# A change to a kernel

A Trainium2 kernel in Tile. Each change is traced through the code before it is run; then its result is given, and at the end why.

## The inputs

From the reference program:

~~~python
D_MODEL = 2048
BATCH = 1
SEQ = 256
DEPTH = 2
D_FF = 4 * D_MODEL
NORM_EPS = 1e-6
MLA_HEADS = 8
MLA_Q_RANK = 512
MLA_KV_RANK = 512
MLA_NOPE_DIM = 128
MLA_ROPE_DIM = 64
MLA_V_DIM = 128
ROPE_THETA = 10000.0
Q_BLOCK = 128
MOBA_HEADS = 8
MOBA_HEAD_DIM = 128
MOBA_BLOCK = 256
MOBA_TOPK = 3
MOBA_Q_CHUNK = 16
DIL_WINDOWS = (128, 512, 2048)
DIL_RATES = (1, 4, 16)
N_DIL = 3
DIL_HEADS_PER_GROUP = 4
DIL_HEAD_DIM = 128
SWA_Q_HEADS = 16
SWA_KV_HEADS = 2
SWA_HEAD_DIM = 64
SWA_WINDOW = 128
BAND = 128
EVEN_IN = MLA_Q_RANK + MLA_KV_RANK + MLA_ROPE_DIM + 3 * MOBA_HEADS * MOBA_HEAD_DIM
EVEN_OUT = MLA_HEADS * MLA_V_DIM + MOBA_HEADS * MOBA_HEAD_DIM
ODD_IN = 3 * N_DIL * DIL_HEADS_PER_GROUP * DIL_HEAD_DIM + (SWA_Q_HEADS + 2 * SWA_KV_HEADS) * SWA_HEAD_DIM
ODD_OUT = DIL_HEADS_PER_GROUP * DIL_HEAD_DIM + SWA_Q_HEADS * SWA_HEAD_DIM
kernel_name = "hybrid_mla_moba_dilated_swa_trunk"
_drawn_inputs = setup_inputs
def setup_inputs(seed: int = 0) -> dict:
    key = jax.random.key(seed)
    ks = jax.random.split(key, 15)
    n_even = (DEPTH + 1) // 2
    n_odd = DEPTH // 2
    f32 = jnp.float32
    def w(k, shape, fan_in):
        return jax.random.normal(k, shape, f32) * fan_in ** -0.5
    def gain(k, shape):
        return 1.0 + 0.05 * jax.random.normal(k, shape, f32)
    return {
        "x": jax.random.normal(ks[0], (BATCH, SEQ, D_MODEL), f32),
        "attn_norm": gain(ks[1], (DEPTH, D_MODEL)),
        "mlp_norm": gain(ks[2], (DEPTH, D_MODEL)),
        "w_up": w(ks[3], (DEPTH, D_MODEL, D_FF), D_MODEL),
        "w_down": w(ks[4], (DEPTH, D_FF, D_MODEL), D_FF),
        "ev_w_in": w(ks[5], (n_even, D_MODEL, EVEN_IN), D_MODEL),
        "ev_q_norm": gain(ks[6], (n_even, MLA_Q_RANK)),
        "ev_w_uq": w(ks[7], (n_even, MLA_Q_RANK, MLA_HEADS * (MLA_NOPE_DIM + MLA_ROPE_DIM)), MLA_Q_RANK),
        "ev_kv_norm": gain(ks[8], (n_even, MLA_KV_RANK)),
        "ev_w_ukv": w(ks[9], (n_even, MLA_KV_RANK, MLA_HEADS * (MLA_NOPE_DIM + MLA_V_DIM)), MLA_KV_RANK),
        "ev_w_out": w(ks[10], (n_even, EVEN_OUT, D_MODEL), EVEN_OUT),
        "od_w_in": w(ks[11], (n_odd, D_MODEL, ODD_IN), D_MODEL),
        "od_sinks": 0.5 * jax.random.normal(ks[12], (n_odd, SWA_Q_HEADS), f32),
        "od_w_out": w(ks[13], (n_odd, ODD_OUT, D_MODEL), ODD_OUT),
        "final_norm": gain(ks[14], (D_MODEL,)),
    }
def setup_inputs(seed=0):
    import zlib
    import numpy as np
    out = dict(_drawn_inputs(seed))
    spreads = {}
    factors = {'ev_q_norm': 8.0, 'ev_kv_norm': 5.621, 'od_sinks': 10.608}
    for name, (base, spread) in spreads.items():
        noise = np.random.default_rng([zlib.crc32(name.encode()), seed]).standard_normal(out[name].shape)
        drawn = base * np.exp(spread * noise) if base else spread * noise
        out[name] = __import__('jax').numpy.asarray(drawn.astype(out[name].dtype))
    for name, factor in factors.items():
        out[name] = (out[name] * factor).astype(out[name].dtype)
    return out
~~~

## The kernel

This version passes the check below. Parts that the changes do not touch are left out, as marked.

~~~python
import math
from contextlib import ExitStack
import numpy as np
import concourse.bass as bass
import concourse.tile as tile
from concourse import mybir
# ... lines 7 to 12 stand in the diff
P = 128
T = 256
D = 2048
KT = D // P
FF = 8192
# ... lines 18 to 26 stand in the diff
    def __init__(self, budget):
# ... lines 28 to 46 stand in the diff
            while job in self.jobs and job[1] <= self.t:
                if job[2] and used and used + job[2] > self.budget:
                    break
                used += job[2]
                self.step(job)
        self.t += 1
# ... lines 53 to 67 stand in the diff
    tmp = ctx.enter_context(tc.tile_pool(name="tmp", bufs=1))
    psum = ctx.enter_context(tc.tile_pool(name="psum", bufs=1, space=bass.MemoryType.PSUM))
# ... lines 70 to 75 stand in the diff
    mm = nc.tensor.matmul
    def f32(ap):
        return ap.bitcast(F32)
    def side():
        return psum.tile([P, 2, 512], F32, name="side", bufs=2)
    def temp():
        return tmp.tile([P, 2, T], F32, name="t", bufs=3)
    def split_into(dst, src, scale=1.0):
# ... lines 84 to 121 stand in the diff
        if b == 0:
            act(acc, xT[b], AF.Square)
        else:
            t = temp()
            act(t, xT[b], AF.Square)
# ... lines 127 to 129 left out
    def sum_squares(acc, ms, size):
        ps = side()
        for tok in range(2):
            mm(ps[:, 0, tok:tok + 1], acc[:, 0, tok * P:(tok + 1) * P], ones[:, 0:1], start=True, stop=True)
        nc.vector.tensor_scalar(ms, ps[:, 0, 0:2], 1.0 / size, EPS, op0=OP.mult, op1=OP.add)
    def broadcast(r, rB):
        ps = side()
        for tok in range(2):
# ... lines 138 to 147 stand in the diff
        else:
            nc.gpsimd.tensor_tensor(r, ms, mhalf, op=OP.pow)
        st["r"] = r
        yield 1, 0.3
        rB = res.tile([P, T], F32, name="rB", bufs=2)
# ... lines 153 to 161 stand in the diff
        if b == 7:
            start_norm(power)
    def x_done(b, g0, power):
        if b == 0:
            new_phase()
        jobs.spawn(x_job(b, g0, power), keys=[("xs", st["n"], b)])
        jobs.step(jobs.owner[("xs", st["n"], b)])
# ... lines 169 to 181 stand in the diff
        return res_
    def evac(ps, dst, scale=None, rB=None):
        t = temp()
        act(t, ps[:, :, T:], AF.Copy, scale=1.0 if scale is None else scale)
        o = dst if rB is None else t
        if scale is None:
            tt(o, ps[:, :, 0:T], t, op=OP.add)
        else:
            stt(o, ps[:, :, 0:T], scale, t, op0=OP.mult, op1=OP.add)
        if rB is not None:
            tt(dst, t, rB[:, None, :].to_broadcast([P, 2, T]), op=OP.mult)
    def scores(pairs, dist, cs, u):
        ps = side()
# ... lines 195 to 209 left out
    def normalise(u, rl):
        for h in range(2):
            nc.vector.tensor_scalar(u[:, h, 0:P], u[:, h, 0:P], rl[:, 0, h:h + 1], None, op0=OP.mult)
            nc.vector.tensor_scalar(u[:, h, P:], u[:, h, P:], rl[:, 1, h:h + 1], None, op0=OP.mult)
    def transpose_p(u, pT):
        ps = side()
        for h in range(2):
            for i in range(3):
# ... lines 218 to 223 stand in the diff
        scores(pairs, dist, cs, u)
        neg_max(u, nm)
        if sink is not None:
            nsk = sink.unsqueeze(1).to_broadcast([P, 2, 2])
            tt(nm, nm, nsk, op=OP.min)
# ... lines 229 to 232 left out
        if sink is not None:
            act(e, e, AF.Exp)
        yield 1, 0
        if sink is not None:
            tt(l, l, e, op=OP.add)
# ... lines 238 to 247 stand in the diff
            o = ps[:, 0, (h % n) * T:(h % n + 1) * T]
            mm(o, v(h, 0), pT[:, h, 0:T], start=(n == 2 or h == 0), stop=False)
            mm(o[:, P:T], v(h, 1), pT[:, h, T:3 * P], start=False, stop=(n == 2 or h == 1))
        split_into(dst, ps[:, 0, 0:n * T].rearrange("p (n t) -> p n t", t=T))
        for k in keys:
            jobs.done.add(k)
    stream = []
# ... lines 255 to 265 stand in the diff
        ps = block.ps
        w = P if block.kind == "K" else T
        hi = hi.rearrange("p (k c) -> p k c", c=w)
        lo = lo.rearrange("p (k c) -> p k c", c=w)
        for n, kt in enumerate(block.chunks[i][1]):
            first = block.count == 0
            block.count += 1
            last = block.count == block.total
            m = block.mov(kt)
            if block.kind == "N":
                for tok in range(2):
                    o = ps[:, tok, 0:T]
                    xh, xl = m[:, tok * P:(tok + 1) * P], m[:, T + tok * P:T + (tok + 1) * P]
# ... lines 279 to 289 left out
        if block.count == block.total:
            block.done(ps)
    def even_mixer():
        g_attn, g_mlp = 0, 32
        pool_ctx = ExitStack()
        E = {}
# ... lines 296 to 301 stand in the diff
            nc.gpsimd.dma_start(dist, c_dist[:, 0:2])
            E["kA"] = pool.tile([P, T], F32, name="kA")
# ... lines 304 to 333 stand in the diff
            rB = tmp.tile([P, T], F32, name="lrB", bufs=1)
            broadcast(r, rB)
            for b in range(2):
                lat = E[name, b]
                for j in range(2):
# ... lines 339 to 341 left out
                ls = E[name, "s", b] = pool.tile([P, 2, 2 * T], F32R, name=f"{name}s{b}")
                split_into(ls, lat)
            jobs.done.add(name)
        def lat_mov(name):
            def m(kt):
# ... lines 347 to 372 stand in the diff
                mm(ps[:, 0, j * T:(j + 1) * T], perm, src[:, j], start=True, stop=True)
            b = temp()
            cosB = E["rope"][:, 0:1].to_broadcast([P, n, T])
            sinB = E["rope"][:, 1:2].to_broadcast([P, n, T])
            tt(b[:, 0:n], ps[:, 0, 0:n * T].rearrange("p (n t) -> p n t", t=T), sinB, op=OP.mult)
# ... lines 378 to 380 left out
        def kpe_done(ps):
# ... lines 382 to 387 left out
            def job():
                rotate(kp, 1, [(slice(0, 64), E["kA"][0:64].unsqueeze(1)),
                               (slice(64, 128), E["kB"][64:128].unsqueeze(1))])
                jobs.done.add("kpe")
# ... lines 392 to 398 stand in the diff
        def dst(i):
            if oT[i] is None:
                oT[i] = E["pool"].tile([P, 2, 2 * T], F32R, name=f"oT{i}")
            return oT[i]
        def moba(pr):
# ... lines 404 to 424 stand in the diff
                    Block("N", w_chunks(ev_w_in, c0 + 2048, kk), mov, dv)]
        uq = ev_w_uq.rearrange("(k p) (h c) -> p k h c", p=P, c=192)
        ukv = ev_w_ukv.rearrange("(k p) (h c) -> p k h c", p=P, c=256)
        kl = list(range(4))
        def cut(view, h0, n, a, b):
            def load(raw):
                rv = raw.rearrange("p (k h c) -> p k h c", h=n, c=b - a)
                for h in range(n):
                    nc.sync.dma_start(rv[:, :, h], view[:, :, h0 + h, a:b])
            return [(load, kl)]
        def mla_rope(r):
            def done(ps):
                qp = E["qp", r] = E["pool"].tile([P, 2, T], F32, name="qp", bufs=2)
                evac(ps, qp, scale=sc_a)
                def job():
                    rotate(qp, 2, [(slice(0, 128), qp)])
                    jobs.done.add(("qp", r))
                    yield 1, 0
                jobs.spawn(job(), keys=[("qp", r)], delay=2, pe=0.9)
            return Block("T", cut(uq, 4 * r, 4, 128, 192), lat_mov("latq"), done)
# ... lines 445 to 466 stand in the diff
        B = [b for pr in range(4) for b in moba(pr)]
        A = [mla(pr) for pr in range(4)]
        A = [mla_rope(0)] + A[0] + A[1] + [mla_rope(1)] + A[2] + A[3]
        for i, b in enumerate(B):
            add(b)
            if 1 <= i < 11 and A:
                add(A.pop(0))
                if i >= 7 and A:
                    add(A.pop(0))
        assert not A
        def o_mov(kt):
# ... lines 478 to 484 stand in the diff
                tt(xT[b], ps[:, :, 0:T], xT[b], op=OP.add)
                tt(xT[b], ps[:, :, T:], xT[b], op=OP.add)
                x_done(b, g0, 1)
            return f
        blocks = [Block("T", chunks(b * T), mov, done(b)) for b in range(8)]
# ... lines 490 to 496 left out
    def odd_mixer():
        g_mlp = 48
        n0 = 3
        pool_ctx = ExitStack()
        E = {}
        mov = xs_of(n0)
        kk = list(range(KT))
        def open_pool():
            pool = E["pool"] = pool_ctx.enter_context(tc.tile_pool(name="odd", bufs=1, reuse_waits="tile"))
            dist = E["dist"] = pool.tile([P, 4, 3 * P], F32, name="odist")
# ... lines 507 to 518 left out
        oD = [None] * 8
# ... lines 520 to 537 left out
        def swa(i):
            view = od_w_in.rearrange("(k p) c -> p k c", p=P)
            chunks = []
            for a in range(0, KT, 4):
                def load(raw, a=a):
                    rv = raw.rearrange("p (k v c) -> p k v c", v=2, c=P)
                    for v in range(2):
# ... lines 545 to 562 stand in the diff
                evac(ps, q, scale=0.125, rB=st["rB"])
                need("skv")
                for h in range(2):
                    j = 2 * i + h
                    oD[j] = E["pool"].tile([P, 1, 2 * T], F32R, name=f"oD{j}")
# ... lines 568 to 577 stand in the diff
        sc = 128.0 ** -0.5
        def dil(sp):
            S = {"n": 0}
            blocks = []
            def tile_(name, shape, bufs):
                return E["pool"].tile(shape, F32, name=name, bufs=bufs)
            def dq(g):
                def done(ps):
                    if g == 0:
                        S["mg"] = tile_("mg", [P, 2, 2, 3], 2)
                    S["q", g] = tile_("dqk", [P, 2, T], 4)
                    evac(ps, S["q", g], scale=sc, rB=st["rB"])
                return done
            def dk(g):
                def done(ps):
                    k = S["k", g] = tile_("dqk", [P, 2, T], 4)
                    evac(ps, k, rB=st["rB"])
                    jobs.spawn(score_job(g), keys=[("ds", sp, g)], delay=2, pe=1.3)
                    if g == 2:
                        jobs.spawn(soft_job(), keys=[("dp", sp)], delay=3)
# ... lines 598 to 627 left out
            def dv(g):
                def done(ps):
                    v = S["v", g] = tile_("qd", [P, 2, T], 4)
                    for tok in range(2):
                        act(v[:, tok], ps[:, tok, 0:T], AF.Copy, scale=st["r"][:, tok:tok + 1])
                    if g == 2:
                        jobs.spawn(pv_job(), keys=[("oc", sp)], delay=1, pe=2.6)
                return done
# ... lines 636 to 663 left out
                def load(raw, a=a):
                    rv = raw.rearrange("p (k c) -> p k c", c=T)
                    for v in range(2):
                        r0 = 512 + 512 * v + 64 * a
                        nc.sync.dma_start(rv[64 * v:64 * v + 64],
                                          od_w_out[r0:r0 + 256].rearrange("(k p) c -> p k c", p=64)[:, :, c0:c0 + T])
# ... lines 670 to 679 left out
    def mlp(layer, last):
        n0 = 2 + 2 * layer
        mov = xs_of(n0)
        g_next = 16
        pool_ctx = ExitStack()
        E = {}
        def open_pool():
            E["pool"] = pool_ctx.enter_context(tc.tile_pool(name=f"mlp{layer}", bufs=1, reuse_waits="tile"))
            if last:
                fn = E["fn"] = E["pool"].tile([P, D], F32, name="fn")
                nc.gpsimd.dma_start(fn, final_norm.unsqueeze(0).to_broadcast([P, D]))
        NGRP = 2
        W = FF // NGRP
# ... lines 693 to 696 left out
            def f(ps):
                r = E["pool"].tile([P, 2, T], F32, name="hr", bufs=3)
                t = temp()
                act(t, ps[:, :, T:], AF.Copy)
                tt(t, ps[:, :, 0:T], t, op=OP.add)
                stt(r, t, 0.0, t, op0=OP.max, op1=OP.mult)
                def job():
                    h = hs[grp, b] = E["pool"].tile([P, 2, 2 * T], F32R, name=f"h{b}")
                    split_into(h, r)
                    jobs.done.add(("h", layer, grp, b))
                    yield 1, 0
                jobs.spawn(job(), keys=[("h", layer, grp, b)], delay=1)
            return f
        def down_done(grp, b):
            def f(ps):
# ... lines 712 to 715 left out
                rB = E.setdefault("rB", st["rB"])
# ... lines 717 to 724 left out
        for grp in range(NGRP):
            for b in range(nb):
                add(Block("T", w_chunks(up, grp * W + b * T, list(range(KT))), mov, up_done(grp, b)))
            def h_mov(kt, grp=grp):
                need(("h", layer, grp, kt // 2))
                return hs[grp, kt // 2][:, kt % 2]
            wd = down[grp * W:(grp + 1) * W]
            for b in range(8):
                add(Block("T", w_chunks(wd, b * T, list(range(W // P))), h_mov, down_done(grp, b)))
        return open_pool, pool_ctx.close
# ... lines 735 to 753 stand in the diff
        jobs.step(jobs.jobs[-1])
    def finish():
        ms = tmp.tile([P, 2], F32, name="ms", bufs=2)
        sum_squares(st["acc"], ms, D)
        r = res.tile([P, 2], F32, name="r", bufs=2)
# ... lines 759 to 843 stand in the diff
_INS = ["x", "attn_norm", "mlp_norm", "w_up", "w_down", "ev_w_in", "ev_q_norm", "ev_w_uq", "ev_kv_norm",
# ... lines 845 to 854 stand in the diff
    cos, sin = np.cos(ang), np.sin(ang)
    rope = np.stack([np.concatenate([cos] * 4), np.concatenate([-sin, sin] * 2)], 1).astype(np.float32)
    q, k = np.arange(P)[:, None], np.arange(P)[None, :]
    d = np.concatenate([q - k, P + q - k, q - k], 1)
    ok = [d >= 0, d >= 0, (d >= 0) & (d < 128), (d >= 0) & (d <= 128),
# ... lines 860 to 866 stand in the diff
    nc = bacc.Bacc("TRN2", target_bir_lowering=False, num_devices=1)
    arrays, args = {}, []
    consts = _constants()
    for name in _INS + list(consts):
# ... lines 871 to 874 left out
        args.append(nc.dram_tensor(name, a.shape, mybir.dt.from_np(a.dtype), kind="ExternalInput").ap())
# ... lines 876 to 880 left out
~~~

## The check

Each version is built for the chip and then run in the instruction-level simulator with its race detector on. The run must end, and the outputs must be finite and agree with the reference within bounds. A version can fail by a data race, a semaphore race, a deadlock, NaN or inf, wrong values, a read of memory that it has not written, or a refusal by the build. The simulator fills memory that was never written with NaN and refuses most reads of bytes that still belong to an earlier tile. Tile gives a tile its slot at its first write; tiles of one tag take their slots in the order in which the code first writes them, while other ready work may be reordered; a deadlock over slots is found when the kernel is built. The race detector takes semaphore waits and drains, with what follows from them, as order. Queue order serves between TensorE's matmuls and transposes, except in the row-tile case below; on another engine it does not order a compute instruction's write after an earlier compute instruction's read, whatever the distance. It also counts as data races, when nothing orders them, two engines on one PSUM bank and 32-partition quadrant, reads included; two matmuls from different row tiles of one tiling mode into one bank and quadrant; and two Pool instructions in which different Q7 cores both read or both write the same 16 partitions, the cores being counted from each operand's start partition. A wait on an engine's compute instruction covers its earlier compute instructions. Most reads of SBUF or PSUM bytes last written under another tensor's name are refused, padding included.

## Change 1, to the kernel above

~~~diff
--- before.py
+++ after.py
@@ -7,6 +7,7 @@
 from concourse._compat import with_exitstack
 F32 = mybir.dt.float32
 F32R = mybir.dt.float32r
+BF16 = mybir.dt.bfloat16
 AF = mybir.ActivationFunctionType
 OP = mybir.AluOpType
 X = mybir.AxisListType.X
@@ -18,9 +19,6 @@
 EPS = 1e-6
 BIG = 1e37
 RAW_BUFS, HI_BUFS, LO_BUFS = 5, 5, 4
-LO_AHEAD = LO_BUFS - 1
-HI_AHEAD = HI_BUFS - 1
-LOAD_AHEAD = RAW_BUFS + LO_AHEAD - 1
 def slopes(n):
     return [float(2.0 ** (-8.0 * (i + 1) / n)) for i in range(n)]
 class Jobs:
@@ -28,19 +26,26 @@
         self.t, self.budget = 0, budget
         self.jobs, self.done, self.owner = [], set(), {}
     def spawn(self, gen, keys=(), delay=0, pe=0.0):
-        job = [gen, self.t + delay, pe]
+        job = [gen, self.t + delay, pe, False]
         self.jobs.append(job)
         for k in keys:
             self.owner[k] = job
     def step(self, job):
+        job[3] = True
         try:
             delay, pe = next(job[0])
             job[1], job[2] = self.t + delay, pe
         except StopIteration:
             self.jobs.remove(job)
+        job[3] = False
     def need(self, key):
         while key not in self.done:
-            self.step(self.owner[key])
+            last = self.owner[key]
+            for job in list(self.jobs):
+                if job in self.jobs and not job[3]:
+                    self.step(job)
+                if job is last or key in self.done:
+                    break
     def tick(self):
         used = 0.0
         for job in list(self.jobs):
@@ -53,15 +58,24 @@
     def drain(self):
         while self.jobs:
             self.step(self.jobs[0])
+class Ring:
+    def __init__(self, jobs, bufs):
+        self.jobs, self.bufs, self.keys = jobs, bufs, []
+    def full(self):
+        return len(self.keys) >= self.bufs and self.keys[-self.bufs] not in self.jobs.done
+    def take(self, key):
+        if self.full():
+            self.jobs.need(self.keys[-self.bufs])
+        self.keys.append(key)
 class Block:
-    def __init__(self, kind, chunks, mov, done, split=None, pre=None):
+    def __init__(self, kind, chunks, mov, done, views=None):
         self.kind, self.chunks, self.mov, self.done = kind, chunks, mov, done
-        self.split, self.pre = split, pre
+        self.views = views
         self.total = sum(len(c[1]) for c in chunks)
         self.count, self.ps = 0, None
 @with_exitstack
 def trunk(ctx, tc, x, attn_norm, mlp_norm, w_up, w_down, ev_w_in, ev_q_norm, ev_w_uq, ev_kv_norm,
-          ev_w_ukv, ev_w_out, od_w_in, od_sinks, od_w_out, final_norm, c_misc, c_rope, c_dist, out):
+          ev_w_ukv, ev_w_out, od_w_in, od_sinks, od_w_out, final_norm, c_perm, c_rope, c_dist, out):
     nc = tc.nc
     wts = ctx.enter_context(tc.tile_pool(name="wts", bufs=1))
     res = ctx.enter_context(tc.tile_pool(name="res", bufs=1))
@@ -70,6 +84,7 @@
     ctx.enter_context(tc.manual_schedule())
     jobs = Jobs(1.7)
     need = jobs.need
+    ring_u, ring_p, ring_qkv = Ring(jobs, 2), Ring(jobs, 2), Ring(jobs, 8)
     act = nc.scalar.activation
     tt = nc.vector.tensor_tensor
     stt = nc.vector.scalar_tensor_tensor
@@ -84,38 +99,53 @@
         act(dst[:, :, 0:T], src, AF.Copy, scale=scale)
         tt(dst[:, :, T:], src, f32(dst[:, :, 0:T]), op=OP.subtract)
     xr = x.rearrange("b (t p) d -> p (b t) d", p=P)
-    x_stack = ExitStack()
-    xin_pool = x_stack.enter_context(tc.tile_pool(name="xin", bufs=1, reuse_waits="tile"))
+    xr = x.rearrange("b (t p) d -> p (b t) d", p=P)
     xin = []
-    for b in range(8):
-        xin.append(xin_pool.tile([P, 2, T], F32, name=f"xin{b}"))
-    misc = res.tile([P, 3, P], F32, name="misc")
-    nc.scalar.dma_start(misc, c_misc)
-    ident, perm, ones = misc[:, 0], misc[:, 1], misc[:, 2]
     NG = 72
-    grow = xin_pool.tile([NG, P], F32, name="grow")
-    nc.scalar.dma_start(grow[0:32], attn_norm.rearrange("l (k p) -> (l k) p", p=P))
-    nc.gpsimd.dma_start(grow[32:64], mlp_norm.rearrange("l (k p) -> (l k) p", p=P))
-    nc.gpsimd.dma_start(grow[64:68], ev_q_norm.rearrange("l (k p) -> (l k) p", p=P))
-    nc.gpsimd.dma_start(grow[68:72], ev_kv_norm.rearrange("l (k p) -> (l k) p", p=P))
-    for b in range(8):
+    gT = res.tile([P, NG], F32, name="gT")
+    g_both = tmp.tile([P, 2, P], F32, name="t", bufs=3)
+    g_first, g_rest = g_both[0:16, 0], g_both[0:56, 1]
+    rows = "l (k p) -> (l k) p"
+    nc.scalar.dma_start(g_first, attn_norm[0:1].rearrange(rows, p=P))
+    jp = tmp.tile([P, P], mybir.dt.int32, name="t", bufs=3)
+    nc.gpsimd.iota(jp, pattern=[[1, P]], base=0, channel_multiplier=-1)
+    misc = res.tile([P, 2, P], F32, name="misc")
+    ident, perm = misc[:, 0], misc[:, 1]
+    warm = tmp.tile([P, 512], BF16, name="t", bufs=3)
+    nc.vector.memset(warm, 0.0)
+    ones = res.tile([P, 2], F32, name="ones")
+    nc.vector.memset(ones, 1.0)
+    nc.vector.tensor_scalar(ident, jp, 0.0, None, op0=OP.is_equal)
+    nc.gpsimd.dma_start(g_rest[0:16], attn_norm[1:2].rearrange(rows, p=P))
+    nc.gpsimd.dma_start(g_rest[16:48], mlp_norm.rearrange(rows, p=P))
+    nc.gpsimd.dma_start(g_rest[48:52], ev_q_norm.rearrange(rows, p=P))
+    nc.gpsimd.dma_start(g_rest[52:56], ev_kv_norm.rearrange(rows, p=P))
+    nc.gpsimd.dma_start(perm, c_perm)
+    def keep_warm(n):
+        ps = side()
+        for _ in range(n):
+            mm(ps[:, 0], warm[:, 0:P], warm, start=True, stop=True)
+    def load_x(b):
         nc.sync.dma_start(xin[b], xr[:, :, b * T:(b + 1) * T])
+    def gains(src, n, c):
+        ps = side()
+        nc.tensor.transpose(ps[:, 0, 0:n], src, ident[0:n, 0:n])
+        nc.vector.tensor_copy(gT[:, c:c + n], ps[:, 0, 0:n])
     mhalf = res.tile([P, 2], F32, name="mhalf")
     nc.vector.memset(mhalf, -0.5)
     xT = [res.tile([P, 2, T], F32, name=f"xT{b}") for b in range(8)]
+    xs_all = res.tile([P, KT, 2 * T], F32R, name="xs")
     st = {}
     def new_phase():
-        st["xs"] = [None] * 8
         st["acc"] = res.tile([P, 2, T], F32, name="acc", bufs=1)
         st["n"] = st.get("n", 0) + 1
     def make_xs(b, g0):
-        n, acc, xs_list = st["n"], st["acc"], st["xs"]
-        xs = xs_list[b] = res.tile([P, 2, 2 * T], F32R, name=f"xs{b}")
+        xs = xs_all[:, 2 * b:2 * b + 2]
         for j in range(2):
             g = gT[:, g0 + 2 * b + j:g0 + 2 * b + j + 1]
             act(xs[:, j, 0:T], xT[b][:, j], AF.Copy, scale=g)
             stt(xs[:, j, T:], xT[b][:, j], g, f32(xs[:, j, 0:T]), op0=OP.mult, op1=OP.subtract)
-        jobs.done.add(("xs", n, b))
+        jobs.done.add(("xs", st["n"], b))
         squares(b)
     def squares(b):
         acc = st["acc"]
@@ -138,10 +168,13 @@
             nc.tensor.transpose(ps[:, 0, tok * P:(tok + 1) * P],
                                 r[:, tok:tok + 1].to_broadcast([P, P]), ident)
         act(rB, ps[:, 0, 0:T], AF.Copy)
-    def norm_job(n, power):
+    def norm_job(n, power, fill_ms=None):
         acc = st["acc"]
         ms = tmp.tile([P, 2], F32, name="ms", bufs=2)
-        sum_squares(acc, ms, D)
+        if fill_ms is None:
+            sum_squares(acc, ms, D)
+        else:
+            fill_ms(ms)
         r = res.tile([P, 2], F32, name="r", bufs=2)
         if power == 1:
             nc.vector.reciprocal(r, ms)
@@ -153,9 +186,9 @@
         broadcast(r, rB)
         st["rB"] = rB
         jobs.done.add(("rB", n))
-    def start_norm(power):
+    def start_norm(power, fill_ms=None):
         n = st["n"]
-        jobs.spawn(norm_job(n, power), keys=[("rB", n)], delay=2, pe=0.6)
+        jobs.spawn(norm_job(n, power, fill_ms), keys=[("rB", n)], delay=2, pe=0.6)
     def x_job(b, g0, power):
         yield 1, 0
         make_xs(b, g0)
@@ -169,13 +202,15 @@
     def xs_of(n):
         def mov(kt):
             need(("xs", n, kt // 2))
-            return st["xs"][kt // 2][:, kt % 2]
+            return xs_all[:, kt]
         return mov
-    def w_chunks(w, c0, kts, per=4):
+    def w_chunks(w, c0, kts, sizes=None):
         view = w.rearrange("(k p) c -> p k c", p=P)
         res_ = []
-        for i in range(0, len(kts), per):
-            ks = kts[i:i + per]
+        i = 0
+        for size in sizes or [4] * (len(kts) // 4):
+            ks = kts[i:i + size]
+            i += size
             def load(raw, a=ks[0], n=len(ks)):
                 nc.sync.dma_start(raw.rearrange("p (k c) -> p k c", c=T)[:, 0:n], view[:, a:a + n, c0:c0 + T])
             res_.append((load, ks))
@@ -218,6 +253,10 @@
                 nc.tensor.transpose(ps[:, h, i * P:(i + 1) * P], u[:, h, i * P:(i + 1) * P], ident)
         act(pT, ps[:, :, 0:3 * P], AF.Copy)
     def att_job(pool, pairs, dist, cs, v, dst, keys, cost, sink=None):
+        me = keys[0]
+        while ring_u.full():
+            yield 1, cost
+        ring_u.take(("u", me))
         u = pool.tile([P, 2, 3 * P], F32, name="u", bufs=2)
         nm = pool.tile([P, 2, 2], F32, name="nm", bufs=3)
         l = pool.tile([P, 2, 2], F32, name="l", bufs=3)
@@ -238,10 +277,17 @@
         rl = pool.tile([P, 2, 2], F32, name="rl", bufs=3)
         nc.vector.reciprocal(rl, l)
         normalise(u, rl)
-        yield 1, 0.7
+        yield 2, 0.7
+        while ring_p.full():
+            yield 1, 0.7
+        ring_p.take(me)
         pT = pool.tile([P, 2, 3 * P], F32, name="pT", bufs=2)
         transpose_p(u, pT)
-        yield 1, 1.3
+        jobs.done.add(("u", me))
+        yield 2, 1.3
+        while not v:
+            yield 1, 1.3
+        v = v[0]
         ps = side()
         n = dst.shape[1]
         for h in range(2):
@@ -255,11 +301,6 @@
     def add(block):
         for i in range(len(block.chunks)):
             stream.append((block, i))
-    def hook(f):
-        stream.append((None, f))
-    def default_split(raw, hi, lo):
-        yield lambda: act(hi, raw, AF.Copy)
-        yield lambda: tt(lo, raw, f32(hi), op=OP.subtract)
     def consume(block, i, hi, lo):
         if block.ps is None:
             block.ps = psum.tile([P, 2, 512], F32, name="mm", bufs=2)
@@ -296,6 +337,9 @@
         phase = {}
         def open_pool():
             pool = E["pool"] = pool_ctx.enter_context(tc.tile_pool(name="even", bufs=1, reuse_waits="tile"))
+            xin.extend(pool.tile([P, 2, T], F32, name=f"oT{b}") for b in range(8))
+        def load_consts():
+            pool = E["pool"]
             rope = E["rope"] = pool.tile([P, 2, T], F32, name="rope")
             nc.gpsimd.dma_start(rope, c_rope)
             dist = E["dist"] = pool.tile([P, 2, 3 * P], F32, name="dist")
@@ -304,30 +348,37 @@
             E["kB"] = pool.tile([P, T], F32, name="kB")
             nc.gpsimd.memset(E["kA"][64:128], 0.0)
             nc.gpsimd.memset(E["kB"][0:64], 0.0)
-        def qkv():
+        def qkv(key):
+            ring_qkv.take(key)
             return E["pool"].tile([P, 2, T], F32, name="qkv", bufs=8)
         n0 = 1
         mov = xs_of(n0)
         def lat_done(name, b, g0):
             def done(ps):
-                need(("rB", n0))
-                lat = E[name, b] = qkv()
-                evac(ps, lat, rB=st["rB"])
+                lat = E[name, b] = qkv(name)
+                evac(ps, lat)
+                if b == 1:
+                    jobs.spawn(lat_job(name, g0), keys=[name], delay=2)
+            return done
+        def lat_job(name, g0):
+            pool = E["pool"]
+            while ("rB", n0) not in jobs.done:
+                yield 1, 0
+            acc = E["pool"].tile([P, 2, T], F32, name="lacc", bufs=1)
+            for b in range(2):
+                lat = E[name, b]
+                tt(lat, lat, st["rB"][:, None, :].to_broadcast([P, 2, T]), op=OP.mult)
                 if b == 0:
-                    acc = E[name, "acc"] = E["pool"].tile([P, 2, T], F32, name="lacc", bufs=1)
                     act(acc, lat, AF.Square)
                 else:
                     t = temp()
                     act(t, lat, AF.Square)
-                    acc = E[name, "acc"]
                     tt(acc, acc, t, op=OP.add)
                     tt(acc[:, 0], acc[:, 0], acc[:, 1], op=OP.add)
-                    jobs.spawn(lat_job(name, g0), keys=[name], delay=2, pe=0.6)
-            return done
-        def lat_job(name, g0):
-            pool = E["pool"]
+                yield 1, 0
+            yield 0, 0.6
             ms = tmp.tile([P, 2], F32, name="ms", bufs=2)
-            sum_squares(E[name, "acc"], ms, 512)
+            sum_squares(acc, ms, 512)
             r = tmp.tile([P, 2], F32, name="lr", bufs=2)
             nc.gpsimd.tensor_tensor(r, ms, mhalf, op=OP.pow)
             yield 1, 0.3
@@ -347,26 +398,21 @@
                 need(name)
                 return E[name, "s", kt // 2][:, kt % 2]
             return m
-        for name, c0, g0 in (("latq", 0, 64), ("latkv", 512, 68)):
-            for b in range(2):
-                add(Block("T", w_chunks(ev_w_in, c0 + b * T, list(range(KT))), mov,
-                          lat_done(name, b, g0), pre=None))
+        lat_blocks = [Block("T", w_chunks(ev_w_in, c0 + b * T, list(range(KT)), sizes), mov, lat_done(name, b, g0))
+                      for name, c0, g0, sizes in (("latq", 0, 64, [2, 2, 4, 4, 4]), ("latkv", 512, 68, None))
+                      for b in range(2)]
+        for i in range(5):
+            stream.extend((b, i) for b in lat_blocks[0:2])
+        add(lat_blocks[2])
+        add(lat_blocks[3])
         def kpe_load(a):
             view = ev_w_in.rearrange("(k p) c -> p k c", p=P)
             return lambda raw: nc.sync.dma_start(
                 raw.rearrange("p (k c) -> p k c", c=64)[:, 0:8], view[:, a:a + 8, 1024:1088])
-        def kpe_split(raw, hi, lo):
+        def kpe_views(dst, raw):
             rv = raw[:, 0:512].rearrange("p (k c) -> p k c", c=64)
-            hv = hi.rearrange("p (k d c) -> p k d c", d=2, c=64)
-            lv = lo.rearrange("p (k d c) -> p k d c", d=2, c=64)
-            def f():
-                for d in range(2):
-                    act(hv[:, :, d], rv, AF.Copy)
-            def g():
-                for d in range(2):
-                    tt(lv[:, :, d], rv, f32(hv[:, :, d]), op=OP.subtract)
-            yield f
-            yield g
+            dv = dst.rearrange("p (k d c) -> p k d c", d=2, c=64)
+            return [(dv[:, :, d], rv) for d in range(2)]
         def rotate(src, n, outs):
             ps = side()
             for j in range(n):
@@ -392,7 +438,7 @@
                 yield 1, 0
             jobs.spawn(job(), keys=["kpe"], delay=2, pe=0.5)
         add(Block("K", [(kpe_load(0), list(range(8))), (kpe_load(8), list(range(8, 16)))], mov, kpe_done,
-                  split=kpe_split))
+                  views=kpe_views))
         sc_b, sc_a = 128.0 ** -0.5, 192.0 ** -0.5
         sl8 = slopes(8)
         oT = [None] * 8
@@ -404,21 +450,20 @@
             c0 = 1088 + pr * T
             S = {}
             def dq(ps):
-                S["q"] = qkv()
+                S["q"] = qkv(("eo", 4 + pr))
                 evac(ps, S["q"], scale=sc_b, rB=st["rB"])
             def dk(ps):
-                S["k"] = qkv()
-                evac(ps, S["k"], rB=st["rB"])
+                k = qkv(("eo", 4 + pr))
+                evac(ps, k, rB=st["rB"])
+                q, S["v"], i = S["q"], [], 4 + pr
+                jobs.spawn(att_job(E["pool"], [[(q[:, h], k[:, h])] for h in range(2)], E["dist"][:, 0],
+                                   [-sl8[2 * pr + h] for h in range(2)], S["v"], dst(i), [("eo", i)], 1.3),
+                           keys=[("eo", i)], delay=2, pe=1.3)
             def dv(ps):
-                v = S["v"] = qkv()
+                v = qkv(("eo", 4 + pr))
                 for tok in range(2):
                     act(v[:, tok], ps[:, tok, 0:T], AF.Copy, scale=st["r"][:, tok:tok + 1])
-                q, k = S["q"], S["k"]
-                i = 4 + pr
-                jobs.spawn(att_job(E["pool"], [[(q[:, h], k[:, h])] for h in range(2)], E["dist"][:, 0],
-                                   [-sl8[2 * pr + h] for h in range(2)],
-                                   lambda h, kb: v[:, kb, h * P:(h + 1) * P], dst(i), [("eo", i)], 1.3),
-                           keys=[("eo", i)], delay=1, pe=1.3)
+                S["v"].append(lambda h, kb: v[:, kb, h * P:(h + 1) * P])
             kk = list(range(KT))
             return [Block("T", w_chunks(ev_w_in, c0, kk), mov, dq),
                     Block("T", w_chunks(ev_w_in, c0 + 1024, kk), mov, dk),
@@ -445,22 +490,22 @@
         def mla(pr):
             S = {}
             def dq(ps):
-                S["q"] = qkv()
+                S["q"] = qkv(("eo", pr))
                 evac(ps, S["q"], scale=sc_a)
             def dk(ps):
-                S["k"] = qkv()
-                evac(ps, S["k"])
-            def dv(ps):
-                v = S["v"] = qkv()
-                act(v, ps[:, :, 0:T], AF.Copy)
+                k = qkv(("eo", pr))
+                evac(ps, k)
                 need("kpe")
                 need(("qp", pr // 2))
-                q, k, qp = S["q"], S["k"], E["qp", pr // 2][:, pr % 2]
+                q, qp, S["v"] = S["q"], E["qp", pr // 2][:, pr % 2], []
                 jobs.spawn(att_job(E["pool"], [[(q[:, 0], k[:, 0]), (qp, E["kA"])],
                                                [(q[:, 1], k[:, 1]), (qp, E["kB"])]], E["dist"][:, 1],
-                                   [-1.0, -1.0], lambda h, kb: v[:, kb, h * P:(h + 1) * P],
-                                   dst(pr), [("eo", pr)], 2.6),
-                           keys=[("eo", pr)], delay=1, pe=2.6)
+                                   [-1.0, -1.0], S["v"], dst(pr), [("eo", pr)], 2.6),
+                           keys=[("eo", pr)], delay=2, pe=2.6)
+            def dv(ps):
+                v = qkv(("eo", pr))
+                act(v, ps[:, :, 0:T], AF.Copy)
+                S["v"].append(lambda h, kb: v[:, kb, h * P:(h + 1) * P])
             return [Block("T", cut(uq, 2 * pr, 2, 0, 128), lat_mov("latq"), dq),
                     Block("T", cut(ukv, 2 * pr, 2, 0, 128), lat_mov("latkv"), dk),
                     Block("N", cut(ukv, 2 * pr, 2, 128, 256), lat_mov("latkv"), dv)]
@@ -478,7 +523,7 @@
             need(("eo", kt // 2))
             return oT[kt // 2][:, kt % 2]
         out_proj(ev_w_out, lambda c0: w_chunks(ev_w_out, c0, list(range(KT))), o_mov, g_mlp)
-        return open_pool, pool_ctx.close
+        return open_pool, pool_ctx.close, load_consts
     def out_proj(w, chunks, mov, g0):
         def done(b):
             def f(ps):
@@ -545,18 +590,10 @@
                         c0 = 4608 + 512 * v + P * i
                         nc.sync.dma_start(rv[:, :, v], view[:, a:a + 4, c0:c0 + P])
                 chunks.append((load, kk[a:a + 4]))
-            def split(raw, hi, lo):
+            def views(dst, raw):
                 rv = raw.rearrange("p (k v h c) -> p k v h c", k=4, v=2, h=2)
-                hv = hi.rearrange("p (k h v c) -> p k h v c", k=4, v=2, h=2)
-                lv = lo.rearrange("p (k h v c) -> p k h v c", k=4, v=2, h=2)
-                def f():
-                    for h in range(2):
-                        act(hv[:, :, h], rv[:, :, :, h], AF.Copy)
-                def g():
-                    for h in range(2):
-                        tt(lv[:, :, h], rv[:, :, :, h], f32(hv[:, :, h]), op=OP.subtract)
-                yield f
-                yield g
+                dv = dst.rearrange("p (k h v c) -> p k h v c", k=4, v=2, h=2)
+                return [(dv[:, :, h], rv[:, :, :, h]) for h in range(2)]
             def done(ps):
                 need(("rB", n0))
                 q = E["pool"].tile([P, 2, T], F32, name="qd", bufs=4)
@@ -568,10 +605,10 @@
                     vs = (E["vA"], E["vB"])
                     jobs.spawn(att_job(E["pool"], [[(q[:, h], E["kA"])], [(q[:, h], E["kB"])]],
                                        E["dist"][:, 0], [-sl16[j], -sl16[j + 8]],
-                                       lambda hh, kb: vs[hh][:, kb], oD[j], [("od", j)], 1.3,
+                                       [lambda hh, kb: vs[hh][:, kb]], oD[j], [("od", j)], 1.3,
                                        sink=E["nsk"][:, j::8]),
                                keys=[("od", j)], delay=2, pe=1.3)
-            return Block("T", chunks, mov, done, split=split)
+            return Block("T", chunks, mov, done, views=views)
         for i in range(4):
             add(swa(i))
         sl12 = slopes(12)
@@ -735,19 +772,17 @@
     def final_block(E, b):
         if b == 0:
             new_phase()
-            st["o"] = []
+            st["o"] = f32(xs_all).rearrange("p k t -> p (k t)")[:, 0:2 * D].rearrange("p (t d) -> p t d", d=D)
         def job():
             yield 2, 0.5
             squares(b)
             ps = side()
-            o = res.tile([P, 2, T], F32, name=f"xs{b}")
-            st["o"].append(o)
             pv = ps[:, 0].rearrange("p (t c) -> p t c", c=T)
             for tok in range(2):
                 for j in range(2):
                     nc.tensor.transpose(pv[:, tok, j * P:(j + 1) * P], xT[b][:, j, tok * P:(tok + 1) * P], ident)
             fn = E["fn"][:, b * T:(b + 1) * T]
-            tt(o, pv, fn[:, None, :].to_broadcast([P, 2, T]), op=OP.mult)
+            tt(st["o"][:, :, b * T:(b + 1) * T], pv, fn[:, None, :].to_broadcast([P, 2, T]), op=OP.mult)
             if b == 7:
                 finish()
         jobs.spawn(job())
@@ -759,85 +794,125 @@
         nc.gpsimd.tensor_tensor(r, ms, mhalf, op=OP.pow)
         o = st["o"]
         ov = out.rearrange("b (t p) d -> p (b t) d", p=P)
-        for b in range(8):
+        H = D // 2
+        for q in range(2):
+            nc.vector.tensor_scalar(o[:, 0, q * H:(q + 1) * H], o[:, 0, q * H:(q + 1) * H], r[:, 0:1], None,
+                                    op0=OP.mult)
+            act(o[:, 1, q * H:(q + 1) * H], o[:, 1, q * H:(q + 1) * H], AF.Copy, scale=r[:, 1:2])
             for tok in range(2):
-                s = o[b][:, tok]
-                if b % 3 == 2:
-                    act(s, s, AF.Copy, scale=r[:, tok:tok + 1])
-                else:
-                    nc.vector.tensor_scalar(s, s, r[:, tok:tok + 1], None, op0=OP.mult)
-            (nc.sync if b % 2 == 0 else nc.scalar).dma_start(ov[:, :, b * T:(b + 1) * T], o[b])
+                nc.sync.dma_start(ov[:, tok, q * H:(q + 1) * H], o[:, tok, q * H:(q + 1) * H])
     phases = []
     for f in (even_mixer, lambda: mlp(0, False), odd_mixer, lambda: mlp(1, True)):
         a = len(stream)
-        opened, closed = f()
-        phases.append((a, opened, closed))
-    starts = {a: i for i, (a, _, _) in enumerate(phases)}
+        phases.append((a,) + tuple(f()))
+    starts = {p[0]: i for i, p in enumerate(phases)}
     total = len(stream)
-    raws, his, los, splits = {}, {}, {}, {}
-    def load(i):
-        if i < total:
+    raws, his, los = {}, {}, {}
+    at = {"load": 0, "hi": 0, "lo": 0}
+    def load_to(n):
+        while at["load"] < min(n, total):
+            i = at["load"]
             block, c = stream[i]
             raws[i] = wts.tile([P, 1024], F32, name="raw", bufs=RAW_BUFS)
             block.chunks[c][0](raws[i])
-    def split_hi(i):
-        if i < total:
+            at["load"] += 1
+    def views(i, dst, raw):
+        block, c = stream[i]
+        if block.views is not None:
+            return block.views(dst, raw)
+        n = T * len(block.chunks[c][1])
+        return [(dst[:, 0:n], raw[:, 0:n])]
+    def hi_to(n):
+        while at["hi"] < min(n, total):
+            i = at["hi"]
             his[i] = wts.tile([P, 1024], F32R, name="hi", bufs=HI_BUFS)
-            los[i] = wts.tile([P, 1024], F32R, name="lo", bufs=LO_BUFS) if False else None
-            splits[i] = None
-            block, _ = stream[i]
-            raw, hi = raws[i], his[i]
-            if block.split is None:
-                act(hi, raw, AF.Copy)
-            else:
-                los[i] = None
-                it = block.split(raw, hi, hi)
-                next(it)()
-    def split_lo(i):
-        if i < total:
-            lo = los[i] = wts.tile([P, 1024], F32R, name="lo", bufs=LO_BUFS)
-            block, _ = stream[i]
-            raw, hi = raws.pop(i), his[i]
-            if block.split is None:
-                tt(lo, raw, f32(hi), op=OP.subtract)
-            else:
-                it = block.split(raw, hi, lo)
-                next(it)
-                next(it)()
-    ps = side()
-    nc.tensor.transpose(ps[:, 0, 0:NG], grow, ident[0:NG, 0:NG])
-    gT = res.tile([P, NG], F32, name="gT")
-    nc.vector.tensor_copy(gT, ps[:, 0, 0:NG])
-    new_phase()
-    for i in range(RAW_BUFS):
-        load(i)
-    for b in range(8):
-        ps = side()
-        pv = ps[:, 0].rearrange("p (j t) -> p j t", t=T)
+            for d, r in views(i, his[i], raws[i]):
+                act(d, r, AF.Copy)
+            at["hi"] += 1
+    def lo_to(n):
+        while at["lo"] < min(n, total):
+            i = at["lo"]
+            los[i] = wts.tile([P, 1024], F32R, name="lo", bufs=LO_BUFS)
+            raw = raws.pop(i)
+            for (d, r), (h, _) in zip(views(i, los[i], raw), views(i, his[i], raw)):
+                tt(d, r, f32(h), op=OP.subtract)
+            at["lo"] += 1
+            load_to(i + 1 + RAW_BUFS)
+    def split_to(n):
+        hi_to(n)
+        lo_to(n)
+    def chunk(i):
+        block, c = stream[i]
+        consume(block, c, his.pop(i), los.pop(i))
+    ss = res.tile([P, 2, 8], F32, name="ss")
+    xp = {}
+    def x_turn(b):
+        xp[b] = side()[:, 0].rearrange("p (j t) -> p j t", t=T)
         for j in range(2):
             for tok in range(2):
-                nc.tensor.transpose(pv[:, j, tok * P:(tok + 1) * P], xin[b][:, tok, j * P:(j + 1) * P], ident)
-        nc.vector.tensor_copy(xT[b], pv)
-        make_xs(b, 0)
-        if b < HI_AHEAD:
-            split_hi(b)
-        if b < LO_AHEAD:
-            split_lo(b)
-    start_norm(2)
-    x_stack.close()
-    for i in range(RAW_BUFS, LOAD_AHEAD):
-        load(i)
-    for i in range(total):
+                nc.tensor.transpose(xp[b][:, j, tok * P:(tok + 1) * P], xin[b][:, tok, j * P:(j + 1) * P], ident)
+    def x_split(b):
+        if b % 2:
+            nc.vector.tensor_copy(xT[b], xp[b])
+        else:
+            act(xT[b], xp[b], AF.Copy)
+        for k in (2 * b, 2 * b + 1):
+            x_k, g, h = xT[b][:, k % 2], gT[:, k:k + 1], xs_all[:, k, 0:T]
+            act(h, x_k, AF.Copy, scale=g)
+            stt(xs_all[:, k, T:], x_k, g, f32(h), op0=OP.mult, op1=OP.subtract)
+        jobs.done.add(("xs", 1, b))
+    def x_squares(b):
+        t = temp()
+        act(t[:, 0], xin[b][:, 0], AF.Square, accum_out=ss[:, 0, b:b + 1])
+        stt(t[:, 1], xin[b][:, 1], 1.0, xin[b][:, 1], op0=OP.mult, op1=OP.mult, accum_out=ss[:, 1, b:b + 1])
+    def first_ms(ms):
+        nc.vector.tensor_reduce(ms, ss, axis=X, op=OP.add)
+        nc.vector.tensor_scalar(ms, ms, 1.0 / D, EPS, op0=OP.mult, op1=OP.add)
+    def x_sums():
+        for b in range(8):
+            yield 1, 0
+            x_squares(b)
+        yield 1, 0
+        start_norm(2, first_ms)
+        jobs.done.add("sums")
+    phases[0][1]()
+    new_phase()
+    keep_warm(6)
+    for b, n in enumerate((1, 2, 3, 4, 4, 5, 5, 5)):
+        load_x(b)
+        load_to(n)
+    x_turn(0)
+    gains(g_first, 16, 0)
+    x_split(0)
+    split_to(1)
+    keep_warm(1)
+    x_turn(1)
+    keep_warm(2)
+    split_to(2)
+    x_split(1)
+    split_to(3)
+    beside = {0: [2, 3], 2: [4, 5], 4: [6, 7]}
+    START = 6
+    for i in range(START):
+        chunk(i)
+        blocks = beside.get(i, [])
+        for b in blocks:
+            x_turn(b)
+        if i == 2:
+            gains(g_rest, 56, 16)
+        split_to(i + 4)
+        for b in blocks:
+            x_split(b)
+        jobs.tick()
+    phases[0][3]()
+    jobs.spawn(x_sums(), keys=["sums"])
+    for i in range(START, total):
         if i in starts:
-            p = starts[i]
-            if p:
-                phases[p - 1][2]()
-            phases[p][1]()
-        load(i + LOAD_AHEAD)
-        split_hi(i + HI_AHEAD)
-        split_lo(i + LO_AHEAD)
-        block, c = stream[i]
-        consume(block, c, his.pop(i), los.pop(i))
+            phases[starts[i] - 1][2]()
+            phases[starts[i]][1]()
+        hi_to(i + HI_BUFS)
+        lo_to(i + LO_BUFS)
+        chunk(i)
         jobs.tick()
     jobs.drain()
     phases[-1][2]()
@@ -845,10 +920,7 @@
         "ev_w_ukv", "ev_w_out", "od_w_in", "od_sinks", "od_w_out", "final_norm"]
 _LAYERED = {"ev_w_in", "ev_w_uq", "ev_w_ukv", "ev_w_out", "od_w_in", "od_w_out"}
 def _constants():
-    misc = np.zeros((P, 3, P), np.float32)
-    misc[:, 0] = np.eye(P)
-    misc[:, 1] = np.eye(P)[np.arange(P) ^ 32]
-    misc[:, 2] = 1.0
+    perm = np.eye(P, dtype=np.float32)[np.arange(P) ^ 32]
     half = 32
     inv = np.float32(10000.0) ** (-np.arange(half, dtype=np.float32) / np.float32(half))
     ang = np.arange(T, dtype=np.float32)[None, :] * inv.astype(np.float32)[:, None]
@@ -860,7 +932,7 @@
           (d >= 0) & (d % 4 == 0), (d >= 0) & (d % 16 == 0)]
     val = [d, 0 * d, d, d, d, d]
     dist = np.stack([np.where(o, v, BIG) for o, v in zip(ok, val)], 1).astype(np.float32)
-    return {"c_misc": misc, "c_rope": np.ascontiguousarray(rope), "c_dist": np.ascontiguousarray(dist)}
+    return {"c_perm": perm, "c_rope": np.ascontiguousarray(rope), "c_dist": np.ascontiguousarray(dist)}
 def kernel(**inputs):
     import concourse.bacc as bacc
     from concourse.bass_utils import run_bass_kernel_spmd
~~~

### Trace

1. Hunks in order.
- Constants: BF16 added and the AHEAD names removed. RAW/HI/LO bufs stay 5/5/4.
- Jobs: a running flag is added, `need` now steps every job up to the owner, and `Ring` is new. Block takes `views`.
- Start-up: the xin pool and `grow` go. `g_both`, `jp` and `warm` take tag "t" (bufs=3). `misc` becomes [P,2,P], and `ones` is its own tile. `xs_all` [P,16,512] replaces xs0..7.
- norm_job gets `fill_ms`; w_chunks gets `sizes`.
- att_job gets ring_u, ring_p, and a list `v` that may fill later.
- Even mixer: xin lives under tags oT0..7. lat_done no longer needs rB; lat_job now waits for it and allocates `lacc` (bufs=1). The latq blocks are interleaved. moba and mla spawn attention at k.
- Views replace split for K and swa blocks. The final output goes into `xs_all`.
- Driver: load_to, hi_to, lo_to, START=6, x_sums.

2. Gains. `g_first` holds 16 rows and goes to gT columns 0..15. `g_rest` fills rows 0:16, 16:48, 48:52 and 52:56, landing at columns 16..31, 32..63, 64..67 and 68..71. These match g0 = 16, 32, 64 and 68. `gains(g_rest, 56, 16)` runs at i=2, before any use of column 16 or above. This closes.

3. Identity. `iota` writes j - p as int32 over all 128 partitions, and `is_equal` 0 gives the identity. `warm` is zeroed by VectorE before `keep_warm(6)`. That PSUM tile is written only by matmuls of 512 columns, which is one bank. The three "t" tiles have their last reads by i=2. The first later `temp()` is in x_squares at tick 7, so there is no blockage.

4. xin under the oT tags. Does an oT write come before the last xin read in code order? The last xin read is x_squares(7) at tick 14 (step 7). Attention jobs are spawned after stream index 20, so `split_into(dst, ...)` comes later. `split_into` covers both halves of oT. Closed.

5. make_xs for the next phase runs only from the done callbacks of out_proj or of the last down blocks, whose moving operands are oT, oC/oD or h. No xs read of the old phase follows in code. The final `o` uses 4096 of the 8192 floats under the same tensor name. Closed.

6. Chunks of size 2. `[2, 2, 4, 4, 4]` sums to 16 and gives 5 chunks. `views` takes `T * len` = 512 or 1024 columns, exactly what consume reads. K views are 8*2*64 = 1024. Stream indices: 0..9 are the two latq blocks alternating, 10..13 latkv b=0, 14..17 latkv b=1, 18..19 the K block, and 20 onward moba. The two latq blocks hold both "mm" slots. Block 0 ends at index 8, before index 10 needs a slot. Closed.

7. Timing of rB. `jobs.t` equals i at the tick of chunk i. x_sums is spawned at t=6. Its first step, at tick 6, yields. Ticks 7..14 run x_squares(0..7), and tick 15 runs `start_norm(2, first_ms)` with delay 2. norm_job runs at tick 17 as far as `yield 1, 0.3`, and at tick 18 broadcasts and adds ("rB", 1). The moba q evac reads `st["rB"]` at index 23, so it is defined by then.

8. lat_job. `jobs.spawn(lat_job(name, g0), keys=[name], delay=2)`: latq is spawned in chunk 9 and is due at 11; latkv is spawned in chunk 17 and is due at 19. latq yields `1, 0` while rB is missing. It stands before norm_job in the list, so at tick 18 it checks before rB is set and yields again. Its first pass beyond the wait is tick 19. latkv's first step is also tick 19, and rB is present. Both have pe 0, so the budget test `if job[2] and used ...` holds neither back.

9. Tick 19 in order:
- latq allocates lacc tile A, multiplies lat b=0, runs `act(acc, lat, AF.Square)`, and does `yield 1, 0`.
- latkv allocates lacc tile B and issues its own `act(acc, lat, AF.Square)`, B's first write.

Tick 20 issues latq's b=1: `act(t, lat, AF.Square)`, `tt(acc, acc, t)`, and the fold. Tick 21 issues its `sum_squares(acc, ms, 512)`, A's last read.

10. Could something step latq further in between? That would take a `need`. The chunks up to 17 need only xs keys, set by x_split. `ring_qkv.take` is not full for the first four lat tiles. `kpe_done` at chunk 19 has left-out lines, but ("rB", 1) is already done, so needing it would step nothing. The two jobs interleave as in step 9.

11. Slot consequence. `name="lacc", bufs=1` gives A and B one slot. B's first write, on ScalarE at tick 19, waits until A's last reader has finished. That reader is the tick 21 matmul, and it depends on the tick 20 `act(t, ...)` on ScalarE, placed behind B's write. The Trainium skill's PSUM page says the ScalarE queue is strict FIFO. In emitted code order, B's write waits for A's release, and that release waits for work behind it on the same queue: a cycle. The kernel enters `tc.manual_schedule()`, so code order is the expected emission order. If unready work could be passed over, latq's later instructions could go first and break the cycle. The new rings for u, pT and qkv count tiles in code order, which fits fixed order. The code before the change kept A and B apart: latkv's first square came at its block b=0, four chunks after latq's job was spawned with delay 2.

12. Other rings. qkv allocation 16 needs ("eo",0), whose v came at allocation 12. Allocation 22 needs ("eo",1), v at 18. Allocation 28 needs ("eo",2), v at 23. No wait on a missing v. `need("latq")` first arises long after tick 19. Closed.

13. x_squares puts per-token sums into `ss[:, tok, b]`, and the reduce over 8 gives ms [P,2]. In phase 1 `st["acc"]` is never written or read, so it should take no slot. Space changes are small: the xin pool is gone, and ss and ones are tiny.

14. Weighing. The riskiest parts apart from lacc, the oT reuse and the ring order, close in steps 4 and 12. The lacc overlap is fixed by the tick arithmetic and does not depend on run-time timing. It leads to a slot cycle unless the scheduler passes over the blocked write. The forecast is a deadlock over the `lacc` slot, found when the kernel is built.

Verdict before the run: it deadlocks (chance of passing: 13 in 100).

### Result

The version deadlocked.

~~~text
DeadlockException: Deadlock detected!
Tile lacc_728 (needed by I-730, InstActivation from kernel.py::372) is waiting for a slot of tag 'lacc' (without tag= or offset=, a tile's tag is its name) of pool 'even' (bufs=1); all of that tag's slots are held by lacc_725.
Tile raw_771 (needed by I-772, InstDMACopy from kernel.py::215) is waiting for a slot of tag 'raw' (without tag= or offset=, a tile's tag is its name) of pool 'wts' (bufs=5); all of that tag's slots are held by raw_621, raw_643, raw_674, raw_702, raw_735.
If the tiles on a line above must be live at the same time, raise bufs= for their tag or give some of them another tag.
  line 949, in kernel: with tile.TileContext(nc) as tc:
~~~

## Trying a fix

Steps 8 to 11 found it: `lacc_728` is latkv's tile, `lacc_725` latq's, and I-730 is latkv's first `Square`. `raw_771` is a load stalled behind the stop. The repair must order the two jobs, since a second 2 KiB slot would press a nearly full SBUF.

~~~diff
--- before.py
+++ after.py
@@ -363,5 +363,5 @@
         def lat_job(name, g0):
             pool = E["pool"]
-            while ("rB", n0) not in jobs.done:
+            while ("rB", n0) not in jobs.done or (name == "latkv" and "latq" not in jobs.done):
                 yield 1, 0
             acc = E["pool"].tile([P, 2, T], F32, name="lacc", bufs=1)
~~~

The latkv job now allocates `lacc` only after latq is done, so every use of latq's tile precedes the next first write; the single `lrB` slot is ordered too. latq stands earlier in the job list, so ticks and `need` still advance it. latkv should end well before its first consumer near chunk 38, and before the qkv ring asks for it. No space is added. The remaining risk is a fault hidden behind this early stop, in attention or later phases. Chance of passing: 77 in 100.

The patched version was refused by the build.

~~~text
DOES NOT COMPILE: [INTERNAL_ERROR] [NCC_INLA001] Unhandled exception with message: === BIR verification failed ===
Reason: Instruction output is consumed by FP32r matmult I-181 but is not rounded to FP32r
Instruction: I-18099
Opcode: TensorTensor
Instruction Source: (TensorTensor: I-18099)Source Kernel "kernel:"File "kernel.py",line 785
Output index: 0
Argument AP:
Access Pattern: [[8192,128],[2048,2],[1,256]]
Offset: 0
Memory Location: {xs_95}@SB<0,91616>(128x32768)#Internal DebugInfo: <xs_95||[128, 16, 512]>
[cut]
~~~

### A second try, on top of the first

The `lacc` deadlock is gone; the build now reaches a fault it hid. The message, cut at its end, says TensorTensor I-18099 at line 785 writes `xs_95` without rounding to FP32r, although FP32r matmul I-181 reads that tensor. Its pattern, 2 rows 2048 apart with 256 columns from offset 0, is `st["o"][:, :, b * T:(b + 1) * T]` at b = 0. The change made `st["o"]` an `f32(xs_all)` view, where it earlier had F32 tiles of its own on the `xs{b}` tags. Step 5 closed this on the shared tensor name, which is what the build objects to. The output needs its own F32 tensor in the same slot. Rounding it to F32R would alter results. The scaling writes in `finish` go through the same view, so the one line mends them too.

~~~diff
--- before.py
+++ after.py
@@ -773,5 +773,5 @@
         if b == 0:
             new_phase()
-            st["o"] = f32(xs_all).rearrange("p k t -> p (k t)")[:, 0:2 * D].rearrange("p (t d) -> p t d", d=D)
+            st["o"] = res.tile([P, 2, D], F32, name="xs")
         def job():
             yield 2, 0.5
~~~

Tag `xs` in pool `res` has one slot of 32 KiB per partition, and the 16 KiB output tile fits it, so no space is added. Its first write waits for the last read of `xs_all`, made by the second MLP's up blocks, all earlier in the code than the final jobs, so no slot cycle arises. The eight jobs write all 4096 columns before `finish` reads them. The simulator has yet to run, so a race or wrong value may still show. Chance of passing: 84 in 100.

The patched version passed the check.

The second run confirms that the deadlock is gone. The last confirms that both edits together pass; the patched version was not run on a chip. The patch cures both faults. Waiting for all of latq orders more than `lacc` needs, giving up overlap with latq's later stages. `st["o"]` is no longer a view of `xs_all`. The nearly full SBUF is an estimate: no run tried `bufs=2`.

## Why change 1 failed

A tag with `bufs=1` serves two jobs safely when the first job's last read is issued before the second job's first write. Otherwise that read, or work that it needs, can stand behind the blocked write, as latq's second square did here on ScalarE. By the printed code, the earlier version kept that order: latq's `sum_squares` was due at tick 9, and latkv's first square came in chunk 11. The change put both behind the wait for rB, and nothing ordered them after it.

The second fault has its own rule, taken from the build's message: a computed result written into a tensor that an FP32r matmul reads has to be rounded to FP32r. The check goes by tensor, not by time, so it does not help that the last such matmul comes earlier. Before the change each output block was an F32 tile of its own, sharing only the slot of `xs{b}`.

On a chip. The build stops while the instructions are being ordered, so no program exists and nothing reaches a chip.

The trace in hindsight. Steps 8, 9 and 11 decided the first fault, and their tick arithmetic recounts correctly. Step 11 left open whether "unready work could be passed over" under `tc.manual_schedule()`; the result settles that nothing broke this cycle. Step 10 noted that part of `kpe_done` is left out, but its conclusion held. Step 5 closed the output in `xs_all` too soon: the order of reads and writes that it gives holds, but it weighed the shared tensor name only as a matter of memory, and the build refused the F32 writes under it. The oT reuse and ring counts of steps 4 and 12 recount, and the first run stopped before testing them; the patched version, which leaves those lines alone, passed with them.

To carry over. When a change makes several jobs wait for one common event before they take a tile of a `bufs=1` tag, count the tick at which each passes the wait. Check that the first job's last read is issued before the second job's first write. When a tensor that FP32r matmuls read is reused for other data, check the dtype of each write to it; a new tile in the same slot keeps the two apart.
